# A change to a kernel

A Trainium2 kernel in Tile. Each change is traced through the code before it is run; then its result is given, and at the end why.

## The inputs

From the reference program:

~~~python
D_MODEL = 1024
BATCH = 1
SEQ = 1024
DEPTH = 1
D_MIX = D_MODEL
POOL_WIDTH = D_MIX // 4
POOL_WINDOWS = (2, 4, 8, 16)
N_POOL_GROUPS = len(POOL_WINDOWS)
POOL_GROUP_DIM = POOL_WIDTH // N_POOL_GROUPS
SSD_WIDTH = D_MIX - POOL_WIDTH
SSD_HEAD_DIM = 64
SSD_HEADS = SSD_WIDTH // SSD_HEAD_DIM
SSD_GROUPS = 4
SSD_HEADS_PER_GROUP = SSD_HEADS // SSD_GROUPS
SSD_STATE = 128
SSD_CONV = 4
SSD_CHUNK = 128
SSD_CONV_DIM = SSD_WIDTH + 2 * SSD_GROUPS * SSD_STATE
IN_PROJ_DIM = POOL_WIDTH + SSD_WIDTH + SSD_CONV_DIM + SSD_HEADS
N_EXPERT_GROUPS = 4
EXPERTS_PER_GROUP = 8
N_EXPERTS = N_EXPERT_GROUPS * EXPERTS_PER_GROUP
TOP_K = 2
EXPERT_FF = 512
MOE_BLOCK = 128
NORM_EPS = 1e-6
N_MIXERS = 4
HEAD_DIM = 64
N_Q_HEADS = D_MODEL // HEAD_DIM
N_KV_HEADS = 4
GQA_GROUP = N_Q_HEADS // N_KV_HEADS
ATTN_Q_DIM = N_Q_HEADS * HEAD_DIM
ATTN_KV_DIM = N_KV_HEADS * HEAD_DIM
ATTN_IN_DIM = ATTN_Q_DIM + 2 * ATTN_KV_DIM
SWA_WINDOW = 128
SWA_BLOCK = 128
MOBA_BLOCK = 256
def setup_inputs(seed=0):
    out = dict(first_inputs(seed))
    for name, value in second_inputs(seed + 1).items():
        if name != "x":
            out[name + "_2"] = value
    return out
def setup_inputs(seed=0):
    import zlib
    import numpy as np
    out = dict(_drawn_inputs(seed))
    spreads = {}
    factors = {'b_group': 6.06,
     'b_router': 4.984,
     'norm_mix_2': 5.799,
     'norm_ffn_2': 4.076,
     'swa_sinks_2': 31.464}
    for name, (base, spread) in spreads.items():
        noise = np.random.default_rng([zlib.crc32(name.encode()), seed]).standard_normal(out[name].shape)
        drawn = base * np.exp(spread * noise) if base else spread * noise
        out[name] = __import__('jax').numpy.asarray(drawn.astype(out[name].dtype))
    for name, factor in factors.items():
        out[name] = (out[name] * factor).astype(out[name].dtype)
    return out
~~~

## The kernel

This version passes the check below. Parts that the changes do not touch are left out, as marked.

~~~python
from collections import deque
from contextlib import ExitStack
import numpy as _np
import concourse.bacc as _bacc
import concourse.bass as bass
import concourse.tile as _tile
from concourse import mybir
from concourse.masks import make_identity
F32 = mybir.dt.float32
F32R = mybir.dt.float32r
BF16 = mybir.dt.bfloat16
I32 = mybir.dt.int32
# ... lines 13 to 26 left out
        self.k, self.slots, self.tiles = k, slots, {}
# ... lines 28 to 34 left out
class _K:
    def __init__(self, es, nc, tc, I, out, dump=None, stop=99):
        self.nc, self.tc, self.I, self.out = nc, tc, I, out
# ... lines 38 to 41 left out
        self.slab = ent(tc.tile_pool(name="slab", bufs=1))
# ... lines 43 to 46 left out
        return self.slab.tile(list(shape), dt, name=f"s{i}")
# ... lines 48 to 62 left out
        nc, I = self.nc, self.I
# ... lines 64 to 134 left out
        nc, I = self.nc, self.I
# ... lines 136 to 238 left out
    def phase1(self):
        nc, I = self.nc, self.I
# ... lines 241 to 555 left out
            nc.tensor.matmul(ps, wp[j], uT[j][:, sl], start=True, stop=True)
            sc = self.vcol("pool_scale", j)
            nc.scalar.activation(hi(j, h), ps, AF.Copy, scale=sc)
            nc.vector.scalar_tensor_tensor(lo(j, h), ps, sc, hi(j, h), op0=ALU.mult, op1=ALU.subtract)
        gm = self.C("gm", [P, 6, 4])
        def gate(p, h):
            sl = slice(h * 512, h * 512 + 512)
            for j in range(3 * p, 3 * p + 3):
                nc.vector.tensor_mul(yT[j][:, sl], yT[j][:, sl], zT[j][:, sl])
                nc.scalar.activation(zT[j][:, sl], yT[j][:, sl], AF.Square)
        def group_norm(p, h):
            sl = slice(h * 512, h * 512 + 512)
            pss = self.bank("t1")
            for i in range(4):
                t = 4 * h + i
                for j in range(3):
                    nc.tensor.matmul(pss[:, 2 * i:2 * i + 2], zT[3 * p + j][:, t * P:(t + 1) * P],
                                     gm[:, 3 * p + j, 2 * p:2 * p + 2], start=(j == 0), stop=(j == 2))
            r2 = self.W("r2", [P, 4, 2])
            self.rstd(pss[:, :8], r2.rearrange("p i g -> p (i g)"), 192)
            rb = self.W("hraw", [P, 4, P])
            nc.gpsimd.tensor_copy(rb.rearrange("p i (g c) -> p i g c", g=2),
                                  r2[:, :, :, None].to_broadcast([P, 4, 2, 64]))
            for jj in (0, 2, 1):
                j = 3 * p + jj
                ps = self.acc()
                for i in range(4):
                    src = rb[:, i, :] if jj == 1 else r2[:, i, jj // 2:jj // 2 + 1].to_broadcast([P, P])
                    nc.tensor.transpose(ps[:, i * P:(i + 1) * P], src, self.ident)
                nc.vector.scalar_tensor_tensor(yT[j][:, sl], yT[j][:, sl], self.vcol("ssd_norm_w", j), ps,
                                               op0=ALU.mult, op1=ALU.mult)
        def split_y(js, h):
            sl = slice(h * 512, h * 512 + 512)
            for j in js:
                nc.scalar.activation(hi(2 + j, h), yT[j][:, sl], AF.Copy)
                nc.vector.tensor_sub(lo(2 + j, h), yT[j][:, sl], hi(2 + j, h))
        for j in (0, 1, 2, 6, 7, 10, 11):
            xbc(j)
        nc.gpsimd.iota(pos, pattern=[[1, 16]], base=1, channel_multiplier=0, allow_small_or_imprecise_dtypes=True)
        for j in range(2):
            for h in range(2):
                w = float(2 << (2 * j + h))
                nc.vector.tensor_scalar(inv16[64 * h:64 * h + 64, j, :], pos[64 * h:64 * h + 64], w, None, op0=ALU.min)
                nc.vector.memset(wcol[64 * h:64 * h + 64, j:j + 1], 1.0 / w)
        nc.vector.reciprocal(inv16, inv16)
        nc.vector.memset(gm, 0.0)
        for j in range(6):
            for h in range(2):
                g = (128 * j + 64 * h) // 192
                nc.vector.memset(gm[64 * h:64 * h + 64, j, g:g + 1], 1.0)
        for c, j in enumerate((3, 4, 5, 8, 9, 12, 13)):
            xbc(j)
            ssd(0, c)
        ssd(0, 7)
        u_tile(0)
        ssd(1, 0)
        pool_windows(0)
        u_tile(1)
        ssd(1, 1)
        ssd(1, 2)
        pool_windows(1)
        c = 3
        for j in range(3):
            self.proj_T(weights(f"z{j}"), P, hi, lo, z_evac(j))
            for _ in range(2):
                if c < 8:
                    ssd(1, c)
                    c += 1
        ring = ([16, 17], [18, 19, 43], [20, 21, 44])
        self.wi = 0
        zw = [self.w_tile(w_in, 256 + j * P, P, ring) for j in (3, 4, 5)]
        wpt = self.S(22, [P, 2, P])
        wp = [wpt[:, j] for j in range(2)]
        nc.gpsimd.memset(wpt, 0.0)
        for j in range(2):
            for h in range(2):
                nc.gpsimd.dma_start(wp[j][64 * h:64 * h + 64, 64 * h:64 * h + 64], I["w_pool"][0, 2 * j + h])
        def z_half(j, h):
            self.proj_half(zw[j - 3], P, hi, lo, h, z_evac(j))
        z_half(3, 0)
        gate(0, 0)
        gate(0, 1)
        z_half(4, 0)
        group_norm(0, 0)
        z_half(5, 0)
        group_norm(0, 1)
        gate(1, 0)
        z_half(3, 1)
        self.phase2_weights()
        pool_map(0, 0)
        pool_map(1, 0)
        split_y((0, 1, 2), 0)
        z_half(4, 1)
        group_norm(1, 0)
        split_y((3, 4, 5), 0)
        z_half(5, 1)
        gate(1, 1)
        def tail():
            pool_map(0, 1)
            pool_map(1, 1)
            split_y((0, 1, 2), 1)
            group_norm(1, 1)
            split_y((3, 4, 5), 1)
        self.tail = tail
        self.ychi, self.yclo = hi, lo
    def bcast_row(self, cols, slot):
        dst = self.S(slot)
        self.bcast_into(dst, cols)
        return dst
    def bcast_into(self, dst, cols):
        nc = self.nc
        for h in range(2):
            ps = self.acc()
            for j in range(4):
                nc.tensor.transpose(ps[:, j * P:(j + 1) * P],
                                    cols[:, 4 * h + j:4 * h + j + 1].to_broadcast([P, P]), self.ident)
            nc.scalar.activation(dst[:, h * 512:(h + 1) * 512], ps, AF.Copy)
    def w_rows(self, src, half, k, raw_slot, hi_slot, lo_slot):
        nc = self.nc
        raw = self.S(raw_slot)
        nc.sync.dma_start(raw, src)
        hi = self.S(hi_slot, dt=F32R)
        lo = self.S(lo_slot, dt=F32R)
        nc.scalar.activation(hi, raw, AF.Copy)
        nc.vector.tensor_sub(lo, raw, hi)
        return hi, lo
    def out_weights(self, half, slots, raws):
        nc = self.nc
        w_out = self.I["w_out"].rearrange("a (k p) n -> (a p) k n", p=P)
        W = []
        for k in range(8):
            raw = self.S(raws[k % len(raws)], [P, 512])
            nc.sync.dma_start(raw, w_out[:, k, half * 512:half * 512 + 512])
            w = self.S(slots[k], [P, 2, 512], F32R)
            nc.scalar.activation(w[:, 0], raw, AF.Copy)
            nc.vector.tensor_sub(w[:, 1], raw, w[:, 0])
            W.append(w)
        return W
    def phase2_weights(self):
        nc = self.nc
        def g1row(half):
            dst = self.W("m", [P, 512])
            ps = self.acc()
            for j in range(4):
                nc.tensor.transpose(ps[:, j * P:(j + 1) * P],
                                    self.modc[:, 16 + 4 * half + j:17 + 4 * half + j].to_broadcast([P, P]), self.ident)
            nc.scalar.activation(dst, ps, AF.Copy)
            return dst
        self.W0 = self.out_weights(0, (31, 32, 33, 34, 35, 36, 37, 38), (16, 17))
        self.g1 = [g1row(0), g1row(1)]
    def phase2(self):
        nc, I = self.nc, self.I
        V = nc.vector
        def tile_half(t, half, W, g):
            sl = slice(half * 512, half * 512 + 512)
            ps = self.acc()
            for k in range(8):
                for n, (a, b) in enumerate(((self.ychi, 0), (self.ychi, 1), (self.yclo, 0))):
                    nc.tensor.matmul(ps, a.of(k, t), W[k][:, b], start=(k == 0 and n == 0), stop=(k == 7 and n == 2))
            tmp = self.W("hraw", [P, 512])
            V.tensor_mul(tmp, ps, g)
            (V if half and t > 5 else nc.gpsimd).tensor_add(self.x1[t][:, sl], self.x1[t][:, sl], tmp)
        self.x1 = []
        def load_x(t):
            xt = self.S((18, 19, 20, 21, 43, 44, 17, 22)[t])
            nc.sync.dma_start(xt, I["x"][0, t * P:(t + 1) * P, :])
            self.x1.append(xt)
        for t in range(4):
            load_x(t)
        tile_half(0, 0, self.W0, self.g1[0])
        tile_half(1, 0, self.W0, self.g1[0])
        self.tail()
        for t in range(4, 8):
            load_x(t)
        for t in range(2, 8):
            tile_half(t, 0, self.W0, self.g1[0])
            if t == 5:
                W1 = self.out_weights(1, (23, 24, 25, 39, 29, 30, 40, 41), (16, 42))
        self.router_start()
# ... lines 735 to 774 left out
        nc, I, tc = self.nc, self.I, self.tc
# ... lines 776 to 995 left out
        at, ov = A("at", [P, 8, 32]), A("ov", [P, 8, 32])
        V.tensor_tensor(ov, rk, caprow, op=ALU.is_ge)
        V.tensor_tensor(at, rk, baserow, op=ALU.add)
# ... lines 999 to 1007 left out
        V.tensor_tensor(at, at, ov, op=ALU.add)
# ... lines 1009 to 1130 left out
        nc, I = self.nc, self.I
# ... lines 1132 to 1363 left out
    def phase5(self):
        nc, I = self.nc, self.I
# ... lines 1366 to 1505 left out
        def v_proj(t):
            if t % 4 == 0:
                vs[t // 4] = self.S((32, 41)[t // 4], [P, 4, 256])
            ps = self.bank("t1" if t in (1, 3) else "a2")
            for k in range(8):
                wh, wl = wv[k // 4]
                for n, (a, b) in enumerate(((hi, wh), (hi, wl), (lo, wh))):
                    nc.tensor.matmul(ps[:, 0:256], a.of(k, t), b[:, k % 4, :],
                                     start=(k == 0 and n == 0), stop=(k == 7 and n == 2))
            return lambda: nc.scalar.activation(vs[t // 4][:, t % 4, :], ps[:, 0:256], AF.Copy, scale=rr[:, t:t + 1])
        def scores(idx):
            b, kv = divmod(idx, 4)
            qs = slice(b * P, (b + 1) * P)
            k0 = 0 if b else 128
            nk = 256 - k0
            m = self.W("am", [P, 4])
            s_ = sc[idx] = self.S((43, 42, 16, 44)[idx % 4], [P, 4, 256]) if b else first[idx // 2][:, idx % 2]
            heads = []
            ps = [self.bank(n) for n in SB[idx % 2]]
            for i in range(4):
                e, g2 = i % 2, i // 2
                h = 4 * kv + i
                pr = slice(64 * e, 64 * e + 64)
                heads.append((i, h, ps[e][:, 256 * g2:256 * g2 + nk]))
                nc.tensor.matmul(heads[i][2], qT[h // 2][pr, qs], kd[kv][pr, b * P - 128 + k0:(b + 1) * P],
                                 start=True, stop=True)
            for i, h, ps in heads:
                V.tensor_tensor_reduce(out=s_[:, i, 0:nk], in0=ps, in1=bias[kv][:, i, k0:256], scale=1.0,
                                       scalar=sink[:, h:h + 1], op0=ALU.add, op1=ALU.max, accum_out=m[:, i:i + 1])
            nm = self.W("anm", [P, 4])
            V.tensor_scalar(nm, m, -1.0, None, op0=ALU.mult)
            es = self.W("aes", [P, 4])
            V.tensor_sub(es, sink[:, 4 * kv:4 * kv + 4], m)
            ms[idx] = nm, es, nk
        def share(idx):
            nm, es, nk = ms.pop(idx)
            s_ = sc[idx]
            den = self.W("aden", [P, 4])
            for i in range(4):
                nc.scalar.activation(s_[:, i, 0:nk], s_[:, i, 0:nk], AF.Exp, bias=nm[:, i:i + 1],
                                     accum_out=den[:, i:i + 1])
            nc.scalar.activation(es, es, AF.Exp)
            V.tensor_add(den, den, es)
            V.reciprocal(den, den)
            if nk > P:
                G.tensor_add(s_[:, :, 0:P], s_[:, :, 0:P], s_[:, :, P:nk])
            G.tensor_tensor(s_[:, :, 0:P], s_[:, :, 0:P], den[:, :, None].to_broadcast([P, 4, P]), op=ALU.mult)
        def turn(idx):
            s_ = sc.pop(idx)
            pt = self.bank(f"t{idx % 2 if idx >= 4 else 0}", [P, 4, P])
            for i in range(4):
                nc.tensor.transpose(pt[:, (i % 2) * 2 + i // 2, :], s_[:, i, 0:P], self.ident)
            out = [self.W("m", [P, 4, P])]
            nc.scalar.activation(out[0], pt, AF.Copy)
            if idx >= 4:
                out.append(self.W("hraw", [P, 4, P]))
                V.tensor_tensor(out[1], pt, self.tri[:, None, :].to_broadcast([P, 4, P]), op=ALU.mult)
            return out
        def values(idx, pTs):
            b, kv = divmod(idx, 4)
            if kv == 0:
                oh[b], ol[b] = self.S(b, [P, 8, P], F32R), self.S(8 + b, [P, 8, P], F32R)
            po = self.bank((("a2", "t2") if b else ("t1", "t2"))[idx % 2], [P, 2, P])
            v = [vs[(b - 1) // 4][:, (b - 1) % 4], vd[:, b % 4]] if b else [vs[0][:, 0]]
            for n, (pT, v_) in enumerate(zip(pTs, v)):
                for e in range(2):
                    nc.tensor.matmul(po[64 * e:64 * e + 64], v_[:, kv * 64:(kv + 1) * 64], pT[:, 2 * e:2 * e + 2, :],
                                     start=(n == 0), stop=(n == len(v) - 1))
            return po
        w_out = I["swa_w_out_2"].rearrange("a (k p) n -> (a p) k n", p=P)
        W, out = [], {}
        def out_weights(k):
            W.append(self.w_rows(w_out[:, k, :], 0, k, (39, 34)[k % 2],
                                 *((36, 31), (17, 22), (33, 35), (37, 40), (23, 24), (25, 26), (27, 28), (41, 32))[k]))
        def out_part(k):
            for t in range(2):
                if k == 0:
                    out[t] = [(n, self.bank(n)) for n in SB[t]]
                for n, (a, b) in enumerate(((oh, 0), (oh, 1), (ol, 0))):
                    for h in range(2):
# ... lines 1586 to 1592 stand in the diff
            for it in range(32 + LAG):
                done = it - LAG
                if done >= 0:
                    pT = turn(done)
                if it < 32:
                    scores(it)
                if 0 < it < 33:
                    share(it - 1)
                b = it // 4
                if it % 4 == 1 and 0 < b < 8:
                    G.tensor_sub(vd[:, b % 4], vs[b // 4][:, b % 4], vs[(b - 1) // 4][:, (b - 1) % 4])
                if low:
                    low()
                    low = None
                if it >= 32:
                    out_part(it - 32)
                if done >= 0:
                    b, kv = divmod(done, 4)
                    po = values(done, pT)
                    oh_, ol_ = oh[b][:, 2 * kv:2 * kv + 2, :], ol[b][:, 2 * kv:2 * kv + 2, :]
                vals = [v_proj(t) for t in fill.get(it, ())]
                if done >= 0:
                    nc.scalar.activation(oh_, po, AF.Copy)
                    low = lambda po=po, oh_=oh_, ol_=ol_: V.tensor_sub(ol_, po, oh_)
                for f in vals:
                    f()
                for k in WT.get(it, ()):
                    out_weights(k)
            low()
            for k in range(3, 8):
                if k > 4:
                    out_weights(k)
                out_part(k)
        for t in range(8):
            x[t] = self.S((18, 19, 20, 21, 43, 44, 42, 16)[t])
            nc.sync.dma_start(x[t], self.h2d[t * P:(t + 1) * P, :])
        self.oh, self.ol, self.wo, self.wo_out = oh, ol, W, out
    FF = 22
    PAIRS = {1: ("a11", "b11"), 2: ("a12", "b21"), 3: ("s4", "b22"), 4: ("a22", "t4"), 5: ("s1", "t1"),
             6: ("s2", "t2"), 7: ("s3", "t3")}
    def phase6(self):
        nc, I = self.nc, self.I
        V, G, A = nc.vector, nc.gpsimd, nc.scalar
        FF, H = self.FF, 512
        x, oh, ol, W = self.x1, self.oh, self.ol, self.wo
        E = mybir.EngineType
        w = I["ffn_w_gate_up_2"].rearrange("a (k p) n -> (a p) k n", p=P)
        wd = I["ffn_w_down_2"].rearrange("a (k p) n -> (a p) k n", p=P)
        FP = FF // 2
        fd = self.tc.dram_tile([FP * P, 7 * H], F32, name="fd")
        td = self.tc.dram_tile([FP * P, 4 * H], F32, name="td")
        nf = self.vcol("norm_ffn_2", 0, 8)
        nfn = self.C("nfn", [P, 8])
        V.tensor_scalar(nfn, nf, -1.0, None, op0=ALU.mult)
        free = deque((29, 30, 34, 38, 39))
        bfree = deque(("a2", "t0", "t1", "t2"))
        held = {}
        def get(key, shape=(P, 1024), dt=F32):
            held[key] = free.popleft()
            return self.S(held[key], shape, dt)
        def put(*keys):
            for k in keys:
                free.append(held.pop(k))
        def bank():
            tag = bfree.popleft()
            return tag, self.bank(tag)
        def half(r):
            return slice(r * H, (r + 1) * H)
        st = {j: {} for j in range(FF)}
        seq = [(0, 1), (1, 1), (0, 2), (1, 2)] + [(j, p) for j in (0, 1) for p in (5, 6, 7, 4, 3)]
        seq += [(j, p) for j in range(2, FF - 2) for p in (1, 4, 6, 7, 5, 2, 3)]
        seq += [(j, p) for p in (1, 2, 4, 6, 7, 5, 3) for j in (FF - 2, FF - 1)]
        first = {j: min(i for i, q in enumerate(seq) if q[0] == j) for j in range(FF)}
        X = {}
        LEAD = 5
        u3s = self.W1("x4", [P, 2, H])
        def load(j):
            for n, c in (("g", 0), ("u", FF)):
                st[j][n] = get((n, j), (P, KC, P))
                nc.sync.dma_start(st[j][n], w[:, :, (c + j) * P:(c + j + 1) * P])
# ... lines 1673 to 2064 left out
def _build(nc, tc, I, out, dump=None, stop=99):
# ... lines 2066 to 2082 left out
    I = {n: nc.dram_tensor(n, a.shape, mybir.dt.from_np(a.dtype), kind="ExternalInput").ap() for n, a in arrays.items()}
# ... lines 2084 to 2094 left out
~~~

## The check

Each version is built for the chip and then run in the instruction-level simulator with its race detector on. The run must end, and the outputs must be finite and agree with the reference within bounds. A version can fail by a data race, a semaphore race, a deadlock, NaN or inf, wrong values, a read of memory that it has not written, or a refusal by the build. The simulator fills memory that was never written with NaN and refuses most reads of bytes that still belong to an earlier tile. Tile gives a tile its slot at its first write; tiles of one tag take their slots in the order in which the code first writes them, while other ready work may be reordered; a deadlock over slots is found when the kernel is built.

## Change 1, to the kernel above

~~~diff
--- before.py
+++ after.py
@@ -1586,7 +1586,7 @@
                         nc.tensor.matmul(out[t][h][1], a[t][:, k, :], W[k][b][:, h * 512:(h + 1) * 512],
                                          start=(k == 0 and n == 0), stop=(k == 7 and n == 2))
         LAG = 3
-        WT = {9: (0,), 11: (1,), 32: (2,), 33: (3,), 34: (4,)}
+        WT = {6: (0,), 10: (1,), 32: (2,), 33: (3,4), 34: (5,)}
         fill = {0: (0,), 1: (1,), 2: (2, 3), 3: (4,), 4: (5,), 5: (6,), 6: (7,)}
         with self.tc.manual_schedule(engines={E.PE, E.DVE, E.Activation, E.Pool}):
             low = None
~~~

### Trace

1. The diff has one hunk, the table `WT`. `out_weights(0)` moves from trip 9 to 6 and `out_weights(1)` from 11 to 10. `out_weights(2)` stays at 32 and `out_weights(3)` at 33. `out_weights(4)` moves from 34 to 33, and a new `out_weights(5)` is issued at 34. Touched: list `W`, raw slots 39 and 34, and slots 36/31, 17/22, 33/35, 37/40, 23/24 and 25/26 of pool `slab`, which has `bufs=1`.

2. Early issue of k=0: raw 39, hi 36, lo 31. Could a reader of older tiles there be left behind? In trip 6 the order is `turn(3)`, `scores(6)`, `share(5)`, `values(3)`, `v_proj(7)`, its evacuation, then `out_weights(0)`. `fill` ends at trip 6, so the last read of `wv`, `hi` and `lo` by `v_proj` precedes the call. Trips 7 and 8 run the same kinds of access as trips 9 to 31: `qT`, `kd`, `bias`, `sc`, `vs`, `vd`. `first` serves idx 0 to 3, and its last reader `turn(3)` also stands earlier. No printed line read only in trips 7 and 8 uses 36, 31 or 39. The owners of those slots before phase 5's loop are left out.

3. k=1 at trip 10: raw 34, hi 17, lo 22. Trip 10 differs from trip 11 by no printed one-off access. Nothing is found there.

4. k=3 and k=4 at trip 33: raws 34 and 39, outputs 37/40 and 23/24. The last `scores` is trip 31, the last `share` is `share(31)` at trip 32. The raw of k=4 takes 39 after k=2's raw, whose ACT and DVE readers were issued in trip 32. That closes by issue order and slot release. `(3,4)` is a legal tuple.

5. Contents of `W` by hand. Trips 6, 10, 32, 33, 33, 34 append k = 0, 1, 2, 3, 4, 5, so `W[5]` is right on leaving the loop. The tail is `for k in range(3, 8): if k > 4: out_weights(k)` then `out_part(k)`. With k=5 the condition holds, so `out_weights(5)` runs a second time. `W` becomes 0,1,2,3,4,5,5,6,7: nine entries.

6. Does the duplicate change what is read? `out_part(k)` indexes `W[k]`. `out_part(5)` takes the first copy of block 5. `out_part(6)` takes `W[6]`, the second copy of block 5, against `oh` rows of k=6. `out_part(7)` takes block 6. Even with every wait satisfied, the projection is wrong by whole blocks.

7. Can the second copy be written at all? Both copies name slots 25 and 26. `self.S` ends in `return self.slab.tile(list(shape), dt, name=f"s{i}")`, so each is a new tile on a tag with one slot. The second hi is first written by `nc.scalar.activation(hi, raw, AF.Copy)`, which needs the first copy's release, hence all of its readers.

8. Who reads the first copy? `out_part(5)` on PE is traced after the second `out_weights(5)`, but on another engine: PE can run parts 3, 4 and 5 while ACT waits. If that were the last reader, the slot would free and only step 6 would remain.

9. `out_part` covers `for t in range(2)`, two of eight token tiles. Phase 5 then saves `self.wo` as `W`, and phase 6 opens with `x, oh, ol, W = self.x1, self.oh, self.ol, self.wo`. The remaining six tiles need the same eight weight blocks, so `W[5]` should be read again in phase 6; those matmuls are left out, yet the handover has this purpose.

10. The cycle that follows: PE's `out_part(6)` reads `W[6]`, the second copy. That copy's ACT write waits for release of slot 25. The release waits for phase 6's matmuls on `W[5]`. Phase 5's block is under `manual_schedule` with PE among its engines, and the tail loop is inside it, so `out_part(7)` stands behind `out_part(6)`; phase 6's matmuls read `W[6]` for each remaining tile too, so a later tile's matmuls on `W[5]` likely stand behind one that waits for the second copy. ACT is likewise stuck before `out_weights(6)`. None of these can move.

11. In the earlier table 5 was absent, so each of the eight slot pairs was written once by `out_weights` in this loop and kept until phase 6. The duplicate alone creates the second owner.

12. Weighing: the moves of k = 0, 1 and 4 look harmless. The duplicate k=5 certainly shifts `W[6]` and `W[7]`, giving wrong values if anything runs. Before that, the slot cycle over s25 should be found when the kernel is built, and it would come first. The forecast is a deadlock, with wrong values as the alternative if the unseen readers of `W[5]` do not close the cycle.

Verdict before the run: it deadlocks (chance of passing: 2 in 100).

### Result

The version deadlocked.

~~~text
DeadlockException: Deadlock detected!
Tile s12_16628 (needed by I-16629, InstDMACopy from kernel.py::1672) is waiting for a slot of tag 's12' (without tag= or offset=, a tile's tag is its name) of pool 'slab' (bufs=1); all of that tag's slots are held by s12_15523.
Tile s43_16630 (needed by I-16631, InstDMACopy from kernel.py::1672) is waiting for a slot of tag 's43' (without tag= or offset=, a tile's tag is its name) of pool 'slab' (bufs=1); all of that tag's slots are held by s43_16253.
Tile s34_16226 (needed by I-16227, InstDMACopy from kernel.py::676) is waiting for a slot of tag 's34' (without tag= or offset=, a tile's tag is its name) of pool 'slab' (bufs=1); all of that tag's slots are held by s34_16190.
Tile s25_16192 (needed by I-16194, InstActivation from kernel.py::679) is waiting for a slot of tag 's25' (without tag= or offset=, a tile's tag is its name) of pool 'slab' (bufs=1); all of that tag's slots are held by s25_16161.
If the tiles on a line above must be live at the same time, raise bufs= for their tag or give some of them another tag.
  line 2085, in kernel: with _tile.TileContext(nc, schedule_with_timeline_sim=True) as tc:
~~~

## Trying a fix

Steps 5, 7 and 10 found it: `s25_16192`, needed at line 679, is block 5's second hi; `s25_16161` is its first. `s34_16226`, block 7's raw, waits behind `s34_16190`, the second copy's raw. The `s12` and `s43` lines likely follow. The tail must skip block 5.

~~~diff
--- before.py
+++ after.py
@@ -1621,5 +1621,5 @@
             low()
             for k in range(3, 8):
-                if k > 4:
+                if k > 5:
                     out_weights(k)
                 out_part(k)
~~~

The tail now issues only blocks 6 and 7, so `W` holds 0 to 7 once each and slots 25/26 get one owner here. `WT` stays as changed. ACT had reached the second block 5 at line 679, so its earlier writes of blocks 0 to 5 obtained their slots. A fault in phase 6 or an unseen alias that the deadlock hid remains possible, but phase 6 receives the same eight blocks as before. Chance of passing: 92 in 100.

The patched version passed the check.

The patched version passed, so the duplicate block 5 was the fault. It was not run on a chip. The patch cures the fault and gives up nothing: `WT` stays as changed, and no order is added. The entries of `WT` passed together, so none was tested alone. That the `s12` and `s43` lines follow rests on left-out lines of phase 6, and the run names no reader there. No other printed place needs mending.

## Why change 1 failed

The rule that decides the case is one live tile per tag at `bufs=1`: `self.S` makes a new tile at each call, and a second one on the same name waits for the last use of the first. It comes from the printed line of `self.S` and from the message.

Before the change the table ended at block 4 and the tail began at block 5, so `if k > 4:` issued each remaining block once. The bound and the table have to move together. The readers of `W[5]` that keep its slot are likely in phase 6, in left-out lines.

On a chip. The build stops while the instructions are being ordered, so no program exists and nothing reaches a chip.

The trace in hindsight. The forecast was right. Steps 5 and 7 decided it, and both hold: block 5 is issued twice, on the same one-slot tags. Step 10 gave the cycle. Step 9, and with it step 10, rested on phase 6 matmuls in left-out lines; the message shows the first tile still held, but does not name its readers. The second fault of step 6, `W[6]` and `W[7]` shifted, never ran, and the patched version removes it with the duplicate. The patched version keeps block 0 at trip 6, block 1 at trip 10 and block 4 at trip 33, and passes, which bears out steps 2 to 4 for these moves taken together.

To carry over. When a prefetch table gains an entry, list every index issued by the table and by the tail loop after it. Where the results are appended to a list and read by index, each must occur once, or the later entries shift. A repeat also makes a second tile on a `bufs=1` tag, which waits for the last reader of the first, even one in a later phase; the build deadlocks if that reader stands behind a use of the second tile.
